# A change to a kernel

A Trainium2 kernel in raw Bass. Each change is traced through the code before it is run; then its result is given, and at the end why.

## The inputs

From the reference program:

~~~python
D_MODEL = 1024
BATCH = 1
SEQ = 256
DEPTH = 2
HEAD_DIM = 64
N_MIX_HEADS = D_MODEL // HEAD_DIM
A_Q_HEADS = N_MIX_HEADS // 2
A_KV_HEADS = 2
B_Q_HEADS = N_MIX_HEADS - A_Q_HEADS
B_KV_HEADS = 2
MIX_WIDTH = (A_Q_HEADS + B_Q_HEADS) * HEAD_DIM
QA_W = A_Q_HEADS * HEAD_DIM
KVA_W = A_KV_HEADS * HEAD_DIM
QB_W = B_Q_HEADS * HEAD_DIM
KVB_W = B_KV_HEADS * HEAD_DIM
IN_WIDTH = QA_W + 2 * KVA_W + QB_W + 2 * KVB_W
SPLITS = [QA_W, QA_W + KVA_W, QA_W + 2 * KVA_W, QA_W + 2 * KVA_W + QB_W,
          QA_W + 2 * KVA_W + QB_W + KVB_W]
BLOCK = 128
WINDOW = 128
GRID_W = 64
ROPE_THETA = 10000.0
ROPE_FREQS = HEAD_DIM // 4
PEER_HEADS = 8
PEER_NKEYS = 128
PEER_EXPERTS = PEER_NKEYS * PEER_NKEYS
PEER_DKEY = 256
PEER_TOPK = 16
PEER_CHUNK = 128
DEEPNORM_ALPHA = (2.0 * DEPTH) ** 0.25
DEEPNORM_BETA = (8.0 * DEPTH) ** -0.25
LN_EPS = 1e-5
RMS_EPS = 1e-6
NEG_INF = -1e30
DEPTH_2 = 1
MEM_LEN = 256
CONV_WIDTH = D_MODEL // 2
CONV_K = 3
ATT_HEADS = 8
KV_GROUPS = 2
def setup_inputs(seed=0):
    out = dict(first_inputs(seed))
    for name, value in second_inputs(seed + 1).items():
        if name != "x":
            out[name + "_2"] = value
    return out
def setup_inputs(seed=0):
    import zlib
    import numpy as np
    out = dict(_drawn_inputs(seed))
    spreads = {}
    factors = {'qn_g': 8.0,
     'kn_g': 7.188,
     'sink': 8.0,
     'gn_a_g': 3.714,
     'gn_b_g': 5.013,
     'pe_kc_2': 7.963}
    for name, (base, spread) in spreads.items():
        noise = np.random.default_rng([zlib.crc32(name.encode()), seed]).standard_normal(out[name].shape)
        drawn = base * np.exp(spread * noise) if base else spread * noise
        out[name] = __import__('jax').numpy.asarray(drawn.astype(out[name].dtype))
    for name, factor in factors.items():
        out[name] = (out[name] * factor).astype(out[name].dtype)
    return out
~~~

## The kernel

This version passes the check below. Parts that the changes do not touch are left out, as marked.

~~~python
import math
import numpy as np
import concourse.bass as bass
from concourse import mybir
from contextlib import ExitStack
P = 128
D = 1024
S = 256
DEPTH = 2
KB = D // P
TT = S // P
HD = 64
CW = 256
# ... lines 14 to 16 left out
QW = CHUNK // 4
# ... lines 18 to 23 left out
N_CONV, N_PROJ2 = 6, 6
# ... lines 25 to 36 left out
def build(nc, A, out):
    F32, U32, I32, F32R = mybir.dt.float32, mybir.dt.uint32, mybir.dt.int32, mybir.dt.float32r
    ALU, ACT, AX = mybir.AluOpType, mybir.ActivationFunctionType, mybir.AxisListType
    MUL, ADD, SUB, MAX = ALU.mult, ALU.add, ALU.subtract, ALU.max
    ctx = ExitStack()
    with ctx:
        def sb(name, shape, dt=F32):
            return ctx.enter_context(nc.sbuf_tensor(name, shape, dt))
        def sem(name):
            return ctx.enter_context(nc.semaphore(name))
# ... lines 47 to 60 left out
        wh = sb("wh", [P, 4, QW], F32R)
        wl = sb("wl", [P, 4, QW], F32R)
        xh = sb("xh", [P, KB, S], F32R)
        xl = sb("xl", [P, KB, S], F32R)
        gains0 = sb("gains0", [P, 2, D])
        gains1 = region(4352, 2, D)
        gains2 = region(10240, 1, D)
# ... lines 68 to 111 left out
        PS = ctx.enter_context(nc.psum_tensor("PS", [P, 8, 512], F32))
# ... lines 113 to 117 left out
        parts_ready = [sem(f"parts_ready{q}") for q in range(4)]
        parts_free = [sem(f"parts_free{q}") for q in range(4)]
# ... lines 120 to 124 left out
        src_ready = sem("src_ready")
# ... lines 126 to 130 left out
        gain_in = [sem(f"gain_in{s}") for s in range(4)]
        gain_free = [sem(f"gain_free{s}") for s in (0, 1)]
        consts_in = [sem(f"consts_in{i}") for i in range(24)]
# ... lines 134 to 137 left out
        arena_free = sem("arena_free")
# ... lines 139 to 167 left out
        ang_ready, trig_ready = sem("ang_ready"), sem("trig_ready")
# ... lines 169 to 171 left out
        pcT_ready, cmp_exp = sem("pcT_ready"), sem("cmp_exp")
        var2_ready, std2_ready = sem("var2_ready"), sem("std2_ready")
        silu_done, act_used = sem("silu_done"), sem("act_used")
        out_ready, out_done = sem("out_ready"), sem("out_done")
        sq_src, sq_done = sem("sq_src"), sem("sq_done")
        acc_seen = sem("acc_seen")
        dve_lows_done = sem("dve_lows_done")
        x_in = sem("x_in")
        dve_own, act_own, pool_own = sem("dve_own"), sem("act_own"), sem("pool_own")
        proj = region(0, TT, 1536)
        qkr = region(3072, TT, 640)
        tmp1 = region(28672, TT, D)
        tmp2 = region(30720, TT, D)
# ... lines 185 to 209 left out
        rope2 = region(12948, 2, 3, HD)
        angs = region(13332, 8, 96)
        pos_f = region(14100, 3)
        invf = region(14103, 32)
# ... lines 214 to 227 left out
        posv = region(16290, 3)
# ... lines 229 to 252 left out
        def _(sp):
            def stream(src, n):
                with sp.Fori(0, n // 2) as i:
                    for s in (0, 1):
                        sp.wait_ge(chunk_free[s], 2)
                        sp.sem_inc(chunk_free[s], -2)
                        sp.dma_start(ring[:, s, :], src(2 * i + s)).then_inc(chunk_in[s], 16)
            def load(src, s):
                sp.wait_ge(chunk_free[s], 2)
                sp.sem_inc(chunk_free[s], -2)
                sp.dma_start(ring[:, s, :], src).then_inc(chunk_in[s], 16)
            def gain(at, *rows, block2=False):
                sp.wait_ge(gain_free[at], 1)
                sp.sem_inc(gain_free[at], -1)
                dst = (gains0, gains1, gains2)[at + block2 * at]
                for i, g in enumerate(rows):
                    sp.dma_start(dst[:, i, 0:g.shape[-1]],
                                 g.partition_broadcast(P)).then_inc(gain_in[2 * at + i], 16)
# ... lines 271 to 273 left out
            for l in range(DEPTH):
                for s in (0, 1):
                    load(A["w_in"][l, s], s)
                sp.wait_ge(arena_free, 1)
                sp.sem_inc(arena_free, -1)
                sp.dma_start(memr[:, :, :], A["mem_2"][0].rearrange("(t p) d -> p t d", p=P)).then_inc(mem_in, 16)
                sp.dma_start(gainm[:, :], A["norm_mem_2"].partition_broadcast(P)).then_inc(memgain_in, 16)
# ... lines 281 to 342 left out
                with sp.Fori(0, N_BACK) as i:
# ... lines 344 to 347 left out
                for s in (0, 1):
                    load_v(NPAIR - 4 + s, s)
                gain(1, A["ln2_g"][l], A["ln2_b"][l])
# ... lines 351 to 357 stand in the diff
                    (peT[:, :, :], A["pe_2"]), (convw[:, :, :], A["conv_2"]),
                    (w2k[:, :, :, :], A["w2_2"]), (invf[:, :], A["c_invf"].partition_broadcast(P)))):
                sp.dma_start(dst, src).then_inc(consts_in[i], 16)
            sp.dma_start(pos_f[:, :].bitcast(I32), A["pos_2"]).then_inc(consts_in[8], 16)
            stream(lambda c: A["w_in_2"][2 + c], N_CONV + N_PROJ2 - 2)
            gain(0, A["norm_attn_out_2"])
            stream(lambda c: A["w1_2"][c], 8)
            gain(1, A["norm_mix_post_2"], block2=True)
# ... lines 366 to 390 left out
        def _(pool):
            def own(ins):
                ins.then_inc(pool_own, 1)
                pool.wait_ge(pool_own, 1)
                pool.sem_inc(pool_own, -1)
# ... lines 396 to 408 left out
            def power(n, at=0):
                pool.wait_ge(var_ready, 1)
                pool.sem_inc(var_ready, -1)
                pool.tensor_tensor(rstd[:, at:at + n], ve[:, at:at + n], mhalf[:, :].to_broadcast([P, n]),
                                   ALU.pow).then_inc(rstd_ready, 1)
            power(TT)
            def low(s, q, parts=3):
                pool.wait_ge(high_ready[q], 1)
                pool.sem_inc(high_ready[q], -1)
                part = pool.tensor_tensor(wl[:, q, :], ring[:, s, q * QW:(q + 1) * QW],
                                          wh[:, q, :].bitcast(F32), SUB)
                if q < parts - 1:
                    part.then_inc(parts_ready[q], 1)
                else:
                    own(part)
                    pool.sem_inc(parts_ready[q], 1)
                    pool.sem_inc(chunk_free[s], parts - 2)
            def chunk(s, parts=3):
                for q in range(parts):
                    low(s, q, parts)
# ... lines 429 to 437 left out
            for l in range(DEPTH):
# ... lines 439 to 449 left out
                for q in (0, 1):
                    pool.wait_ge(high_ready[q], 1)
                    pool.sem_inc(high_ready[q], -1)
                    pool.tensor_tensor(wl[:, q, :], ring[:, 0, q * QW:(q + 1) * QW],
                                       wh[:, q, :].bitcast(F32), SUB).then_inc(parts_ready[0] if q == 0 else pool_own, 1)
                pool.wait_ge(pool_own, 1)
                pool.sem_inc(pool_own, -1)
                pool.sem_inc(parts_ready[1], 1)
# ... lines 458 to 477 left out
                def kv_lows(s, q0):
                    for q in (q0, q0 + 1):
# ... lines 480 to 483 left out
                        if q < 3:
                            part.then_inc(parts_ready[q], 1)
                        else:
                            own(part)
                            pool.sem_inc(parts_ready[3], 1)
# ... lines 489 to 494 left out
                power(16)
                kv_lows(0, 2)
                power(4, 16)
                kv_lows(1, 0)
                power(4, 24)
# ... lines 500 to 507 stand in the diff
                    low(0, q, 4)
                power(TT)
                low(0, 3, 4)
                low_rest(N_WQ, 4)
                pool.sem_inc(pool_lows_done, 1)
                with pool.Fori(0, N_ROUTE // 2):
                    for s in (0, 1):
                        for q in (0, 2):
                            pool.wait_ge(high_ready[q], 1)
                            pool.sem_inc(high_ready[q], -1)
                            pool.tensor_tensor(wl[:, q, :], ring[:, s, q * QW:(q + 1) * QW],
                                               wh[:, q, :].bitcast(F32), SUB).then_inc(
# ... lines 520 to 522 left out
                        pool.sem_inc(parts_ready[2], 1)
# ... lines 524 to 548 left out
        def _(pe):
# ... lines 550 to 559 left out
            def to_xT(src):
                for t in range(TT):
                    pe.wait_ge(src_ready, 1)
                    pe.sem_inc(src_ready, -1)
                    transposes(2 + t, act_full, [(ps2(2 + t)[:, k * P:(k + 1) * P], src[:, t, k * P:(k + 1) * P])
                                                 for k in range(KB)])
            def xh_in(t):
                pe.wait_ge(xh_ready[t], 1)
                pe.sem_inc(xh_ready[t], -1)
# ... lines 569 to 613 stand in the diff
            def chunks(n, first, f, full):
                first(full)
                f(1, full)
                with pe.Fori(0, n // 2 - 1):
                    for s in (0, 1):
                        f(s, full)
            def rows_by_chunk(s, full, width=CW):
                pe.wait_ge(slot_free[s], 1)
                pe.sem_inc(slot_free[s], -1)
                for q in range(4):
                    pe.wait_ge(parts_ready[q], 1)
                    pe.sem_inc(parts_ready[q], -1)
# ... lines 626 to 631 left out
                    if q < 3:
                        last.then_inc(parts_free[q], 1)
                last.then_inc(full[s], 1)
            def chunk_by_cols(s, full):
                pe.wait_ge(slot_free[s], 1)
                pe.sem_inc(slot_free[s], -1)
                for q in range(4):
                    pe.wait_ge(parts_ready[q], 1)
                    pe.sem_inc(parts_ready[q], -1)
# ... lines 641 to 646 left out
                    if q < 3:
                        last.then_inc(parts_free[q], 1)
# ... lines 649 to 653 left out
            def weigh(begin=False, end=False):
                for j in range(2):
                    pe.wait_ge(wst_ready[j], 1)
                    pe.sem_inc(wst_ready[j], -1)
                    for c in range(2):
                        q = 2 * j + c
                        pe.wait_ge(parts_ready[q], 1)
                        pe.sem_inc(parts_ready[q], -1)
# ... lines 662 to 666 left out
                        if c == 0:
                            last.then_inc(parts_free[q], 1)
# ... lines 669 to 716 left out
            for l in range(DEPTH):
# ... lines 718 to 722 left out
                def turn_mem():
                    for t in range(TT):
                        pe.wait_ge(src_ready, 1)
                        pe.sem_inc(src_ready, -1)
# ... lines 727 to 729 left out
                pe.wait_ge(src_ready, 1)
                pe.sem_inc(src_ready, -1)
# ... lines 732 to 746 left out
                def kv_quarter(i):
# ... lines 748 to 755 left out
                    pe.wait_ge(parts_ready[q], 1)
                    pe.sem_inc(parts_ready[q], -1)
                    for b in range(2):
                        for k in range(2):
                            for j, (w, x) in enumerate(((wh, xh), (wh, xl), (wl, xh))):
                                cols = w[:, q, k * CW:(k + 1) * CW]
                                rows = x[:, 2 * q + k, :]
                                if l == 0:
                                    cols, rows = rows, cols
# ... lines 765 to 823 left out
                pe.wait_ge(src_ready, 1)
                pe.sem_inc(src_ready, -1)
# ... lines 826 to 846 left out
            pe.wait_ge(src_ready, 1)
            pe.sem_inc(src_ready, -1)
# ... lines 849 to 868 left out
            pe.wait_ge(src_ready, 1)
            pe.sem_inc(src_ready, -1)
# ... lines 871 to 893 left out
            pe.wait_ge(src_ready, 1)
            pe.sem_inc(src_ready, -1)
# ... lines 896 to 915 left out
            pe.wait_ge(src_ready, 1)
            pe.sem_inc(src_ready, -1)
# ... lines 918 to 930 left out
            for t in range(TT):
                pe.wait_ge(src_ready, 1)
                pe.sem_inc(src_ready, -1)
# ... lines 934 to 960 left out
        def _(act):
            def high(s, q):
                if q == 0:
                    act.wait_ge(chunk_in[s], 16)
                    act.sem_inc(chunk_in[s], -16)
# ... lines 966 to 972 stand in the diff
                    between()
                def chunk(c, s, later=True):
                    for q in range(3):
                        high(s, q)
                    if result:
                        result(c - 1, 1 - s)
# ... lines 979 to 987 stand in the diff
                        chunk(2 * i + 2, 0)
                if n % 2 == 0:
                    chunk(n - 1, 1)
                if result:
                    result(n - 1, (n - 1) % 2)
                if following:
                    for q in range(4):
                        high(n % 2, q)
                if late:
                    late(n - 2, n % 2)
                    late(n - 1, 1 - n % 2)
            def evac(s, dst, src, parts=None):
                act.wait_ge(act_full[s], 1)
                act.sem_inc(act_full[s], -1)
                if parts is not None:
                    act.sem_inc(parts_free[3], 1)
                act.activation(dst, src, ACT.Copy).then_inc(slot_free[s], 1)
# ... lines 1005 to 1011 left out
            def squares(src):
                act.wait_ge(sq_src, 1)
                act.sem_inc(sq_src, -1)
                act.activation(tmp2[:, 0, :], src, ACT.Square, accum_out=mv[:, 0, 0:1]).then_inc(sq_done, 1)
            def squares_to_xT():
                squares(h[:, 0, :])
                to_xT()
            def halves(s):
                return PS[:, 2 * s:2 * s + 2, 0:CW]
            def attention(units, scale, sink=lambda u: False, turned=None, beside=None):
                def exps(u):
# ... lines 1023 to 1025 left out
                    for r in range(4):
                        src = shf[:, u % 2, r, :] if raw is None else ps2(u % 2)[:, r * S:(r + 1) * S]
# ... lines 1028 to 1042 left out
                for u in range(units):
                    half = turned and u + 1 == units // 2
# ... lines 1045 to 1058 left out
            act.dma_start(qkg[:, :, :], A["qk_g"].partition_broadcast(P)).then_inc(consts_in[20], 16)
            act.dma_start(sinks[:, :, :], A["sink"].partition_broadcast(P)).then_inc(consts_in[21], 16)
            for q in range(4):
                act.sem_inc(parts_free[q], 1)
            act.sem_inc(kv_free, 1)
            for l in range(DEPTH):
# ... lines 1065 to 1075 left out
                def kv_done(u):
                    c = u // 2
                    if u % 2:
                        act.wait_ge(kv_full, 1)
                        act.sem_inc(kv_full, -1)
                        act.sem_inc(parts_free[3], 1)
# ... lines 1082 to 1112 left out
                def expert(c, s, j, first=False, kept=False):
                    act.wait_ge(act_full[j], 1)
                    act.sem_inc(act_full[j], -1)
                    act.sem_inc(parts_free[2 * j + 1], 1)
# ... lines 1117 to 1170 left out
                def cast(buf, j, first=False):
                    act.wait_ge(gated_ready[j], 1)
                    act.sem_inc(gated_ready[j], -1)
                    if not first:
                        act.wait_ge(wst_used[j], 1)
                        act.sem_inc(wst_used[j], -1)
                        act.sem_inc(parts_free[2 * j + 1], 1)
# ... lines 1178 to 1187 left out
                with act.Fori(0, N_BACK + 1):
                    for k in range(4):
                        weights(k % 2, back[k])
                for k in range(2):
                    weights(k, back[k])
                for j in range(2):
# ... lines 1194 to 1201 stand in the diff
                act.activation(angs[:, 7, :], angs[:, 3, :], ACT.Sin).then_inc(trig_ready, 1)
            def raw_out():
# ... lines 1204 to 1210 stand in the diff
            act.activation(gate[:, :, :], gate[:, :, :], ACT.Exp, scale=-1.0).then_inc(gate_exp, 1)
            for kv in range(2):
                act.wait_ge(act_full[kv], 1)
                act.sem_inc(act_full[kv], -1)
                act.sem_inc(chunk_free[1], 2)
                act.activation(hid[0:2 * NCMP, kv, :], PS[0:2 * NCMP, 2 * kv, 0:CW],
# ... lines 1217 to 1238 left out
            def silu(c, s):
                act.wait_ge(act_full[s], 1)
                act.sem_inc(act_full[s], -1)
                act.sem_inc(parts_free[3], 1)
# ... lines 1243 to 1255 left out
        def _(dve):
            def own(ins):
                ins.then_inc(dve_own, 1)
                dve.wait_ge(dve_own, 1)
                dve.sem_inc(dve_own, -1)
            def bc(ap, *shape):
                return ap.to_broadcast([P, *shape])
            def power(n, scale, eps, sums):
                dve.tensor_scalar(ve[:, 0:n], sums, scale, eps, MUL, ADD).then_inc(var_ready, 1)
                dve.wait_ge(rstd_ready, 1)
                dve.sem_inc(rstd_ready, -1)
            def layer_norm(src, dst, at, taken=None, to=src_ready):
# ... lines 1268 to 1275 left out
                dve.tensor_scalar(ve[:, 0:TT], mv[:, :, 1], 1.0, 1e-5, MUL, ADD).then_inc(var_ready, 1)
                for i in range(2):
                    dve.wait_ge(gain_in[2 * at + i], 16)
                    dve.sem_inc(gain_in[2 * at + i], -16)
                g = (gains0, gains1)[at]
                for t in range(TT):
                    own(dve.scalar_tensor_tensor(tmp2[:, t, :], src[:, t, :], mv[:, t, 0:1], g[:, 0, :], SUB, MUL))
                    if t == 0:
                        dve.wait_ge(rstd_ready, 1)
                        dve.sem_inc(rstd_ready, -1)
                    part = dve.scalar_tensor_tensor(dst[:, t, :], tmp2[:, t, :], rstd[:, t:t + 1], g[:, 1, :], MUL, ADD)
# ... lines 1287 to 1293 stand in the diff
                                             scale=1.0, scalar=0.0, op0=MUL, op1=ADD, accum_out=mv[:, t, 0:1])
                own(dve.engine_nop())
                power(TT, 1.0 / width, 1e-6, mv[:, :, 0])
                dve.wait_ge(gain_in[2 * at], 16)
                dve.sem_inc(gain_in[2 * at], -16)
                for t in range(TT):
                    part = dve.scalar_tensor_tensor(dst[:, t, 0:width], src[:, t, 0:width], rstd[:, t:t + 1],
                                                    (gains0, gains2)[at][:, 0, 0:width], MUL, MUL)
                    if ready:
                        part.then_inc(src_ready, 1)
                own(dve.engine_nop())
                dve.sem_inc(gain_free[at], 1)
            def sum_of_squares(src, t, to):
                dve.tensor_tensor_reduce(out=tmp2[:, t, 0:src.shape[-1]], in0=src, in1=src, scale=1.0, scalar=0.0,
                                         op0=MUL, op1=ADD, accum_out=to)
            def ask_power(sums):
                dve.tensor_scalar(ve[:, 0:TT], sums, 1.0 / D, 1e-6, MUL, ADD).then_inc(var_ready, 1)
            def power_in():
                dve.wait_ge(rstd_ready, 1)
                dve.sem_inc(rstd_ready, -1)
            def gain_of(at):
                dve.wait_ge(gain_in[2 * at], 16)
                dve.sem_inc(gain_in[2 * at], -16)
                return (gains0, gains2)[at][:, 0, :]
            def residual_rows(at):
                g = gain_of(at)
                for c in range(4):
                    s, cols = c % 2, slice(CW * c, CW * (c + 1))
                    if c:
                        low(s, 3)
                    take_rows(s)
                    own(dve.tensor_copy(o_all[:, :, cols], PS[:, 2 * s:2 * s + 2, 0:CW]))
# ... lines 1326 to 1332 left out
                    dve.tensor_tensor(o_all[:, :, cols], o_all[:, :, cols],
                                      bc(g[:, cols].unsqueeze(1), TT, CW), MUL)
                own(dve.engine_nop())
                dve.sem_inc(gain_free[at], 1)
                power_in()
                for t in range(TT):
                    part = dve.scalar_tensor_tensor(h[:, t, :], o_all[:, t, :], rstd[:, t:t + 1], h[:, t, :], MUL, ADD)
                    if t == 0:
                        part.then_inc(sq_src, 1)
                own(dve.engine_nop())
            def rms_shared(dst, at):
                sum_of_squares(h[:, 1, :], 1, mv[:, 1, 0:1])
                own(dve.engine_nop())
                dve.wait_ge(sq_done, 1)
                dve.sem_inc(sq_done, -1)
                ask_power(mv[:, :, 0])
                low(0, 3)
                g = gain_of(at)
                own(dve.tensor_tensor(dst[:, 0, :], h[:, 0, :], g, MUL))
                power_in()
                dve.tensor_scalar(dst[:, 0, :], dst[:, 0, :], rstd[:, 0:1], None, MUL).then_inc(src_ready, 1)
                dve.scalar_tensor_tensor(dst[:, 1, :], h[:, 1, :], rstd[:, 1:2], g, MUL, MUL).then_inc(src_ready, 1)
                own(dve.engine_nop())
                dve.sem_inc(gain_free[at], 1)
            def residual_out(at):
                g = gain_of(at)
# ... lines 1359 to 1366 left out
                for t in range(TT):
                    dve.scalar_tensor_tensor(h[:, t, :], o_all[:, t, :], rstd[:, t:t + 1], h[:, t, :],
                                             MUL, ADD).then_inc(out_ready, 1)
            def take_rows(s):
                dve.wait_ge(dve_full[s], 1)
                dve.sem_inc(dve_full[s], -1)
                dve.sem_inc(parts_free[3], 1)
            def low(s, q, freed=1):
                dve.wait_ge(high_ready[q], 1)
                dve.sem_inc(high_ready[q], -1)
                part = dve.tensor_tensor(wl[:, q, :], ring[:, s, q * QW:(q + 1) * QW],
                                         wh[:, q, :].bitcast(F32), SUB)
                if q < 3:
                    part.then_inc(parts_ready[q], 1)
                else:
                    own(part)
                    dve.sem_inc(parts_ready[3], 1)
                    dve.sem_inc(chunk_free[s], freed)
# ... lines 1385 to 1420 left out
            def shift(u, s, scale, biased=None, sink=None):
# ... lines 1422 to 1433 left out
                if sink is not None:
                    dve.tensor_tensor(snk[:, u % 4, :], sink, mx[:, b, :], SUB).then_inc(sinkarg_ready, 1)
# ... lines 1436 to 1439 left out
            for s in (0, 1):
                dve.sem_inc(gain_free[s], 1)
# ... lines 1442 to 1444 left out
            dve.sem_inc(x_in, -16)
            layer_norm(h, h, 0)
            for i in (20, 21):
# ... lines 1448 to 1459 stand in the diff
                                    ).then_inc(slot_free[c % 2], 1)
                def values_of(ab):
                    at = 640 if ab == 0 else 1408
# ... lines 1463 to 1467 left out
                dve.sem_inc(src_ready, 1)
# ... lines 1469 to 1474 left out
                if l == 0:
                    for t in range(TT):
                        dve.tensor_tensor_reduce(out=tmp2[:, t, :], in0=memr[:, t, :], in1=memr[:, t, :],
                                                 scale=1.0, scalar=0.0, op0=MUL, op1=ADD, accum_out=mv[:, t, 0:1])
# ... lines 1479 to 1484 stand in the diff
                dve.wait_ge(memgain_in, 16)
                dve.sem_inc(memgain_in, -16)
                for t in range(TT):
                    dve.scalar_tensor_tensor(memr[:, t, :], memr[:, t, :], rstdm[:, t:t + 1], gainm,
                                             MUL, MUL).then_inc(src_ready, 1)
                def qk_squares(lo, hi):
                    qk = proj[:, :, lo:hi]
                    sq = tmp1[:, :, lo:hi]
                    own(dve.tensor_tensor(sq, qk, qk, MUL))
                    own(dve.tensor_reduce(ve[:, 0:20].rearrange("p (t h) -> p t h", t=TT)[:, :, lo // HD:hi // HD],
                                          sq.rearrange("p t (h d) -> p t h d", d=HD), AX.X, ADD))
# ... lines 1496 to 1502 stand in the diff
                qk_squares(512, 640)
                dve.tensor_scalar(ve2[:, :], ve[:, 0:20], 1.0 / HD, 1e-6, MUL, ADD).then_inc(var_ready, 1)
                values_of(0)
# ... lines 1506 to 1521 left out
                def finish(u, s):
# ... lines 1523 to 1541 left out
                    if u > 2:
                        own(dve.engine_nop())
                        c = slice(k, k + 4) if u > 3 else slice(0, 16)
                        dve.tensor_scalar(ve[:, c], ve[:, c], 1.0 / HD, 1e-6, MUL, ADD).then_inc(var_ready, 1)
                def late(u):
# ... lines 1547 to 1559 left out
                    if g:
                        part.then_inc(src_ready, 1)
                dve.wait_ge(gain_in[2], 16)
                dve.sem_inc(gain_in[2], -16)
                attention(8, first, finish, mem_lows, late, kv_lows)
                dve.sem_inc(gain_free[1], 1)
                low(0, 3)
                low_xT()
                for i in range(N_O // 2):
                    for s in (0, 1):
# ... lines 1570 to 1573 left out
                        dve.scalar_tensor_tensor(h[:, :, c], h[:, :, c], ALPHA,
                                                 PS[:, 2 * s:2 * s + 2, 0:CW], MUL,
                                                 ADD).then_inc(dve_own, 1)
# ... lines 1577 to 1687 left out
                dve.sem_inc(src_ready, 1)
# ... lines 1689 to 1733 left out
                def gated(c, buf, arrived, n, j):
                    if j == 0:
                        dve.wait_ge(arrived, n)
                        dve.sem_inc(arrived, -n)
                    a = buf[:, j * S:(j + 1) * S]
                    dve.tensor_tensor(a, a, arena[:, bass.ts(2 * c + j, S)], MUL).then_inc(gated_ready[j], 1)
                def stage(buf, j):
                    dve.wait_ge(cast_ready[j], 1)
                    dve.sem_inc(cast_ready[j], -1)
                    dve.tensor_tensor(wst[1][:, j, :], buf[:, j * S:(j + 1) * S], wst[0][:, j, :].bitcast(F32),
                                      SUB).then_inc(wst_ready[j], 1)
# ... lines 1745 to 1764 left out
                with dve.Fori(0, N_BACK) as i:
                    for k in range(4):
                        weights(k % 2, back[k], reloaded(4 * i + k + 1, (k + 1) % 4), acts_used[k])
# ... lines 1768 to 1819 stand in the diff
                    take_rows(s)
                    dve.tensor_copy(proj2[:, :, bass.ds(512 * i + 256 * s, 256)],
                                    PS[:, 2 * s:2 * s + 2, 0:CW]).then_inc(slot_free[s], 1)
            own(dve.engine_nop())
            dve.sem_inc(src_ready, 1)
# ... lines 1825 to 1828 left out
            dve.tensor_copy(proj2[:, :, 1024:1024 + CW], PS[:, 0:2, 0:CW]).then_inc(slot_free[0], 1)
# ... lines 1830 to 1861 left out
            dve.sem_inc(src_ready, 1)
# ... lines 1863 to 1894 left out
            dve.sem_inc(src_ready, 1)
# ... lines 1896 to 1920 left out
            for t, s in ((0, 1), (1, 0)):
# ... lines 1922 to 1926 left out
                dve.tensor_tensor(o_all[:, t, 0:512].rearrange("p (h d) -> p h d", d=HD),
                                  PS[:, 2 * s, :].rearrange("p (h d) -> p h d", d=HD),
                                  bc(dn_c[:, t, :].unsqueeze(2), 8, HD), MUL).then_inc(slot_free[s], 1)
            own(dve.engine_nop())
            dve.sem_inc(src_ready, 1)
# ... lines 1932 to 2040 left out
def layout(x):
    a = dict(shape_constants())
    heads = lambda at: [at + HD * i + j for i in PERM for j in range(HD)]
    cols = heads(768) + list(range(1280, 1536)) + heads(0) + list(range(512, 768))
# ... lines 2045 to 2061 left out
    cols = list(range(1536)) + heads(1536) + list(range(2048, w.shape[1]))
# ... lines 2063 to 2088 left out
~~~

## The check

Each version is built for the chip and then run in the instruction-level simulator with its race detector on. The run must end, and the outputs must be finite and agree with the reference within bounds. A version can fail by a data race, a semaphore race, a deadlock, NaN or inf, wrong values, a read of memory that it has not written, or a refusal by the build. The simulator fills memory that was never written with NaN and refuses most reads of bytes that still belong to an earlier tile. The race detector takes semaphore waits and drains, with what follows from them, as order. Queue order serves between TensorE's matmuls and transposes, except in the row-tile case below; on another engine it does not order a compute instruction's write after an earlier compute instruction's read, whatever the distance. It also counts as data races, when nothing orders them, two engines on one PSUM bank and 32-partition quadrant, reads included; two matmuls from different row tiles of one tiling mode into one bank and quadrant; and two Pool instructions in which different Q7 cores both read or both write the same 16 partitions, the cores being counted from each operand's start partition. A wait on an engine's compute instruction covers its earlier compute instructions. Most reads of SBUF or PSUM bytes last written under another tensor's name are refused, padding included.

## Change 1, to the kernel above

~~~diff
--- before.py
+++ after.py
@@ -351,7 +351,7 @@
             stream(lambda c: A["w_in_2"][c], 2)
             sp.wait_ge(arena_free, 1)
             sp.sem_inc(arena_free, -1)
-            gain(1, A["norm_mix_pre_2"], block2=True)
+            sp.dma_start(gains2[:, 0, :], A["norm_mix_pre_2"].partition_broadcast(P)).then_inc(gain_in[2], 16)
             for i, (dst, src) in enumerate((
                     (causal[:, :, :], A["c_causal"]), (cmpbias[:, :, :], A["c_cmpbias"]),
                     (cmpmask[:, :, :], A["c_cmpmask"]), (hmask[:, :], A["c_hmask"]),
@@ -500,8 +500,8 @@
                 kv_lows(1, 2)
                 power(4, 20)
                 low(0, 0)
+                power(4, 28)
                 low(0, 1)
-                power(4, 28)
                 low(0, 2)
                 low_rest(N_O)
                 for q in range(3):
@@ -569,45 +569,57 @@
             def first_rows(full):
                 pe.wait_ge(slot_free[0], 1)
                 pe.sem_inc(slot_free[0], -1)
-                for t in range(TT):
-                    xh_in(t)
-                    for q in range(4):
-                        if t == 0:
-                            pe.wait_ge(parts_ready[q], 1)
-                            pe.sem_inc(parts_ready[q], -1)
-                        for k in range(2):
-                            for i, w in enumerate((wh, wl)):
-                                pe.matmul(PS[:, t, 0:CW], xh[:, 2 * q + k, t * P:(t + 1) * P],
-                                          w[:, q, k * CW:(k + 1) * CW], start=q + k + i == 0, stop=False)
+                def high(t, q):
+                    for k in range(2):
+                        for i, w in enumerate((wh, wl)):
+                            pe.matmul(PS[:, t, 0:CW], xh[:, 2 * q + k, t * P:(t + 1) * P],
+                                      w[:, q, k * CW:(k + 1) * CW], start=q + k + i == 0, stop=False)
+                xh_in(0)
+                for q in range(4):
+                    pe.wait_ge(parts_ready[q], 1)
+                    pe.sem_inc(parts_ready[q], -1)
+                    high(0, q)
+                xh_in(1)
+                for q in range(2):
+                    high(1, q)
                 for t in range(TT):
                     pe.wait_ge(slot_free[2 + t], 1)
-                    for q in range(4):
+                for q in range(4):
+                    if q > 1:
+                        high(1, q)
+                    for t in range(TT):
                         for k in range(2):
                             last = pe.matmul(PS[:, t, 0:CW], xl[:, 2 * q + k, t * P:(t + 1) * P],
                                              wh[:, q, k * CW:(k + 1) * CW], start=False, stop=q + k == 4)
-                        if t and q < 3:
-                            last.then_inc(parts_free[q], 1)
+                    if q < 3:
+                        last.then_inc(parts_free[q], 1)
                 last.then_inc(full[0], 1)
             def first_cols(full):
                 pe.wait_ge(slot_free[0], 1)
                 pe.sem_inc(slot_free[0], -1)
-                for t in range(TT):
-                    xh_in(t)
-                for q in range(4):
+                def cols(b, k):
+                    return slice(k * CW + b * P, k * CW + (b + 1) * P)
+                def high(q):
                     pe.wait_ge(parts_ready[q], 1)
                     pe.sem_inc(parts_ready[q], -1)
                     for b in range(2):
                         for k in range(2):
                             for i, w in enumerate((wh, wl)):
-                                pe.matmul(PS[:, b, 0:S], w[:, q, k * CW + b * P:k * CW + (b + 1) * P],
-                                          xh[:, 2 * q + k, :], start=q + k + i == 0, stop=False)
+                                pe.matmul(PS[:, b, 0:S], w[:, q, cols(b, k)], xh[:, 2 * q + k, :],
+                                          start=q + k + i == 0, stop=False)
+                for t in range(TT):
+                    xh_in(t)
+                for q in range(2):
+                    high(q)
                 for t in range(TT):
                     pe.wait_ge(slot_free[2 + t], 1)
                 for q in range(4):
+                    if q > 1:
+                        high(q)
                     for b in range(2):
                         for k in range(2):
-                            last = pe.matmul(PS[:, b, 0:S], wh[:, q, k * CW + b * P:k * CW + (b + 1) * P],
-                                             xl[:, 2 * q + k, :], start=False, stop=q + k == 4)
+                            last = pe.matmul(PS[:, b, 0:S], wh[:, q, cols(b, k)], xl[:, 2 * q + k, :], start=False,
+                                             stop=q + k == 4)
                     if q < 3:
                         last.then_inc(parts_free[q], 1)
                 last.then_inc(full[0], 1)
@@ -966,7 +978,8 @@
                 act.wait_ge(parts_free[q], 1)
                 act.sem_inc(parts_free[q], -1)
                 act.activation(wh[:, q, :], ring[:, s, q * QW:(q + 1) * QW], ACT.Copy).then_inc(high_ready[q], 1)
-            def high_parts(n, between=None, result=None, peel=0, late=None, following=False):
+            def high_parts(n, between=None, result=None, peel=0, late=None, following=False,
+                           mid=None):
                 for q in range(4):
                     high(0, q)
                 if between:
@@ -979,9 +992,11 @@
                     high(s, 3)
                     if late and later:
                         late(c - 2, s)
-                if peel:
-                    chunk(1, 1, False)
-                    chunk(2, 0)
+                for i in range(peel):
+                    chunk(2 * i + 1, 1, i > 0)
+                    chunk(2 * i + 2, 0)
+                if mid:
+                    mid()
                 if n > 2:
                     with act.Fori(peel, (n - 1) // 2) as i:
                         chunk(2 * i + 1, 1)
@@ -1194,8 +1209,7 @@
                     act.wait_ge(wst_used[j], 1)
                     act.sem_inc(wst_used[j], -1)
                     act.sem_inc(parts_free[2 * j + 1], 1)
-            def to_xT_and_trig():
-                squares_to_xT()
+            def trig():
                 act.wait_ge(ang_ready, 1)
                 act.sem_inc(ang_ready, -1)
                 act.activation(angs[:, 6, :], angs[:, 2, :], ACT.Sin)
@@ -1204,7 +1218,7 @@
                 for t in range(TT):
                     evac(t, kcvT[:, :, t * P:(t + 1) * P], ps2(t)[:, 0:2 * P].rearrange("p (k n) -> p k n", k=2))
                 act.drain().then_inc(evac_done, 1)
-            high_parts(N_CONV + N_PROJ2 - 2, to_xT_and_trig)
+            high_parts(N_CONV + N_PROJ2 - 2, squares_to_xT, peel=2, mid=trig)
             high_parts(2, raw_out)
             act.wait_ge(gate_arg, 1)
             act.sem_inc(gate_arg, -1)
@@ -1287,7 +1301,8 @@
                     if to is src_ready or t == 0:
                         part.then_inc(to, 1)
                 own(dve.engine_nop())
-                dve.sem_inc(gain_free[at], 1)
+                if to is src_ready:
+                    dve.sem_inc(gain_free[at], 1)
             def rms_norm(src, dst, at, width=D, ready=True):
                 for t in range(TT):
                     dve.tensor_tensor_reduce(out=tmp2[:, t, 0:width], in0=src[:, t, 0:width], in1=src[:, t, 0:width],
@@ -1448,12 +1463,13 @@
                 dve.wait_ge(consts_in[i], 16)
                 dve.sem_inc(consts_in[i], -16)
             for l in range(DEPTH):
-                dve.sem_inc(arena_free, 1)
+                if l == 0:
+                    dve.sem_inc(arena_free, 1)
                 low(0, 3)
                 low_xT()
                 def take_proj(c):
                     at = (3 + c) % N_IN * CW
-                    if c:
+                    if 0 < c < 4:
                         low(c % 2, 3)
                     take_rows(c % 2)
                     dve.tensor_copy(proj[:, :, at:at + CW], PS[:, 2 * (c % 2):2 * (c % 2) + 2, 0:CW]
@@ -1479,6 +1495,7 @@
                     own(dve.engine_nop())
                     dve.tensor_scalar(rstdm[:, :], mv[:, :, 0], 1.0 / D, 1e-6, MUL, ADD).then_inc(memvar_ready, 1)
                 take_proj(3)
+                low(0, 3)
                 if l == 0:
                     dve.wait_ge(memrstd_ready, 1)
                     dve.sem_inc(memrstd_ready, -1)
@@ -1496,7 +1513,7 @@
                 own(dve.engine_nop())
                 qk_squares(0, 256)
                 take_proj(4)
-                own(dve.engine_nop())
+                low(1, 3)
                 qk_squares(256, 512)
                 take_proj(5)
                 own(dve.engine_nop())
@@ -1768,52 +1785,57 @@
                 for k in range(5):
                     weights(k % 2, back[k % 4], reloaded(4 * N_BACK + k + 1, (k + 1) % 4),
                             acts_used[k] if k < 2 else None)
+                own(dve.engine_nop())
+                dve.sem_inc(arena_free, 1)
                 weights(1, back[1])
                 dve.sem_inc(dve_lows_done, 1)
                 dve.wait_ge(acc_ready, 1)
                 dve.sem_inc(acc_ready, -1)
                 layer_norm(acc, h, 1, None, src_ready if l + 1 < DEPTH else sq_src)
-            dve.sem_inc(arena_free, 1)
             rms_shared(tmp1, 1)
             low_xT()
-            for i in range(9):
-                dve.wait_ge(consts_in[i], 16)
-            own(dve.tensor_copy(posv[:, :], pos_f[:, :].bitcast(I32)))
             a3 = angs[:, :, :].rearrange("p q (a f) -> p q a f", a=3)
-            own(dve.tensor_tensor(a3[:, 0, :, :], bc(posv[:, :].unsqueeze(2), 3, 32),
-                                  bc(invf[:, :].unsqueeze(1), 3, 32), MUL))
-            magic = 1.5 * 2.0 ** 23
-            own(dve.tensor_scalar(angs[:, 1, :], angs[:, 0, :], 1 / (2 * math.pi), magic, MUL, ADD))
-            own(dve.tensor_scalar(angs[:, 1, :], angs[:, 1, :], magic, None, SUB))
-            c1 = 6.28125
-            c2 = round((2 * math.pi - c1) * 2 ** 20) / 2 ** 20
-            c3 = 2 * math.pi - c1 - c2
-            for at, (src, c) in enumerate(((0, c1), (2, c2), (3, c3))):
-                own(dve.scalar_tensor_tensor(angs[:, 2 + at, :], angs[:, 1, :], -c, angs[:, src, :], MUL, ADD))
-            pi = float(np.float32(3.1415925))
-            own(dve.tensor_scalar(angs[:, 2, :], angs[:, 4, :], pi, -pi, ALU.min, MAX))
-            own(dve.tensor_scalar(angs[:, 3, :], angs[:, 4, :], math.pi / 2, None, ADD))
-            own(dve.tensor_scalar(angs[:, 5, :], angs[:, 3, :], math.pi, -2 * math.pi, ALU.is_gt, MUL))
-            own(dve.tensor_tensor(angs[:, 3, :], angs[:, 3, :], angs[:, 5, :], ADD))
-            own(dve.tensor_scalar(angs[:, 3, :], angs[:, 3, :], pi, -pi, ALU.min, MAX))
-            dve.sem_inc(ang_ready, 1)
-            dve.wait_ge(trig_ready, 1)
-            dve.sem_inc(trig_ready, -1)
-            for half in range(2):
-                c = slice(32 * half, 32 * half + 32)
-                dve.tensor_copy(rope2[:, 0, :, c], a3[:, 7, :, :])
-                dve.tensor_scalar(rope2[:, 1, :, c], a3[:, 6, :, :], 1.0 if half else -1.0, None, MUL)
-            own(dve.engine_nop())
+            def reduced_angles():
+                for i in range(9):
+                    dve.wait_ge(consts_in[i], 16)
+                own(dve.tensor_copy(posv[:, :], pos_f[:, :].bitcast(I32)))
+                own(dve.tensor_tensor(a3[:, 0, :, :], bc(posv[:, :].unsqueeze(2), 3, 32),
+                                      bc(invf[:, :].unsqueeze(1), 3, 32), MUL))
+                magic = 1.5 * 2.0 ** 23
+                own(dve.tensor_scalar(angs[:, 1, :], angs[:, 0, :], 1 / (2 * math.pi), magic, MUL, ADD))
+                own(dve.tensor_scalar(angs[:, 1, :], angs[:, 1, :], magic, None, SUB))
+                c1 = 6.28125
+                c2 = round((2 * math.pi - c1) * 2 ** 20) / 2 ** 20
+                c3 = 2 * math.pi - c1 - c2
+                for at, (src, c) in enumerate(((0, c1), (2, c2), (3, c3))):
+                    own(dve.scalar_tensor_tensor(angs[:, 2 + at, :], angs[:, 1, :], -c, angs[:, src, :], MUL, ADD))
+            def angles():
+                pi = float(np.float32(3.1415925))
+                own(dve.tensor_scalar(angs[:, 2, :], angs[:, 4, :], pi, -pi, ALU.min, MAX))
+                own(dve.tensor_scalar(angs[:, 3, :], angs[:, 4, :], math.pi / 2, None, ADD))
+                own(dve.tensor_scalar(angs[:, 5, :], angs[:, 3, :], math.pi, -2 * math.pi, ALU.is_gt, MUL))
+                own(dve.tensor_tensor(angs[:, 3, :], angs[:, 3, :], angs[:, 5, :], ADD))
+                own(dve.tensor_scalar(angs[:, 3, :], angs[:, 3, :], pi, -pi, ALU.min, MAX))
+                dve.sem_inc(ang_ready, 1)
+            def tables():
+                dve.wait_ge(trig_ready, 1)
+                dve.sem_inc(trig_ready, -1)
+                for half in range(2):
+                    c = slice(32 * half, 32 * half + 32)
+                    dve.tensor_copy(rope2[:, 0, :, c], a3[:, 7, :, :])
+                    dve.tensor_scalar(rope2[:, 1, :, c], a3[:, 6, :, :], 1.0 if half else -1.0, None, MUL)
+                own(dve.engine_nop())
             def take_conv(s, at):
                 take_rows(s)
                 dve.tensor_copy(convT[:, at, :], PS[:, 2 * s:2 * s + 2, 0:S]).then_inc(slot_free[s], 1)
-            take_conv(0, slice(0, 2))
-            low(1, 3)
-            take_conv(1, slice(2, 4))
-            with dve.Fori(1, N_CONV // 2) as i:
-                for s in (0, 1):
-                    low(s, 3)
-                    take_conv(s, bass.ds(4 * i + 2 * s, 2))
+            beside = {1: reduced_angles, 2: angles}
+            for c in range(N_CONV):
+                if c:
+                    low(c % 2, 3)
+                if c in beside:
+                    beside[c]()
+                take_conv(c % 2, slice(2 * c, 2 * c + 2))
+            tables()
             with dve.Fori(0, (N_PROJ2 - 2) // 2) as i:
                 for s in (0, 1):
                     low(s, 3)
~~~

### Trace

1. The diff in order.
- SP: `gain(1, A["norm_mix_pre_2"], block2=True)` becomes a bare DMA into `gains2` with `.then_inc(gain_in[2], 16)`.
- Pool: `power(4, 28)` moves ahead of `low(0, 1)`.
- PE: `first_rows` and `first_cols` put the high products of q 2 and 3 after the `slot_free[2 + t]` waits (banks 0 and 1, `parts_ready`, `parts_free`).
- ACT: `high_parts` gains `mid` and a looped `peel`; `trig` runs in `mid`.
- DVE: `layer_norm` raises `gain_free[at]` only if `to is src_ready`; `arena_free` is raised once before the layers and inside each layer ahead of the last `weights` and the `layer_norm`; `low(0, 3)` and `low(1, 3)` leave `take_proj`; the angle work is spread over the conv chunks.

2. Pool. Is the order of `var_ready` requests kept? `power(4, 20)` still precedes `power(4, 28)`, with `low(0, 0)` between them as before. Only `low(0, 1)` now comes later, and it feeds `parts_ready[1]`. DVE's `attention` lines that lead to the request are left out, so a cycle through them cannot be formed from the print. No finding.

3. PE `first_rows`. Bank t=0 gets q=0..3 high, bank t=1 gets q=0,1 high; both slots are awaited; then q=0 low on both banks, q=1 low on both, high(1,2), low q=2, high(1,3), low q=3. `start` is true only at q=k=i=0, once per bank and first in it. `stop=q + k == 4` holds at q=3, k=1, the last matmul of each bank. `parts_free[q]` sits on the t=1 low matmul, which follows every use of part q, since matmuls complete in order. This closes.

4. PE `first_cols`. q=0,1 high, then low 0, low 1, high 2, low 2, high 3, low 3. Could waiting for slots before `parts_ready[2]` deadlock? The slots depend on `xl` being formed. In the callers behind `rms_shared`, DVE does `low(0, 3)` before `low_xT()`, which needs `high_ready[3]`, and ACT gives this in the first four `high(0, q)` calls without any part being freed by this chunk; for `peer_wq` Pool does all four lows. Nothing there needs PE to take part 2. The slice `cols(b, k)` equals the old one. This closes.

5. ACT peel. n=10, peel=2: chunks 1,2 then 3,4, then `mid`, then `Fori(2, 4)` gives 5,6 and 7,8, then `chunk(9, 1)`. All ten are covered. With peel=1 the pair is `chunk(1, 1, False)`, `chunk(2, 0)`, as before.
`trig` waits for `ang_ready`, which DVE raises in `angles()` at c=2. To reach c=2 DVE needs chunks 0 to 2 high; ACT has issued chunks up to 4 before stopping. Chunk 4's `high(0, 3)` needs `parts_free[3]` from DVE's take of chunk 3. DVE reaches that after `angles()` and without `trig_ready`; `tables()` stands after c=5. For c=5 DVE needs chunk 5's highs, issued after `trig`, whose wait was already satisfied at c=2. No cycle.

6. DVE `take_proj`. Lows run for c=1,2,3 inside, then `low(0, 3)` for chunk 4 and `low(1, 3)` for chunk 5: five plus the one before the loop, six in all. Does the dropped `engine_nop` before `qk_squares(256, 512)` leave the projection copy unordered? `low(1, 3)` has q=3 and ends in `own(part)`; the check says that a wait on an engine's compute instruction covers its earlier compute instructions, so the copy into `proj` is complete. This closes.

7. Count of `arena_free`. Raises: one at l=0, one at each layer's end, three in all. SP takes it at l=0, l=1 and before the `gains2` DMA, three. Balanced. The `own(dve.engine_nop())` before it covers DVE's earlier arena reads, `gated` among them. The inside of `weights` is left out.

8. Count of `gain_free[1]`. In the last layer `layer_norm(acc, h, 1, None, sq_src)` no longer raises it and the bare DMA no longer takes it. `rms_shared(tmp1, 1)` raises it afterwards for the later `gain(1, ..., block2=True)`. The count balances, but the old wait also did a second job: it held the `gains2` DMA until the `layer_norm` had consumed `gain_in[2]`.

9. Who may now meet the waits on `gain_in[2]`? In layer 1 SP issues `gain(1, A["ln2_g"][l], A["ln2_b"][l])`: `ln2_g` gives +16 to `gain_in[2]`, `ln2_b` +16 to `gain_in[3]`. SP then streams two chunks of `w_in_2`, takes `arena_free`, and issues the `gains2` DMA, +16 to `gain_in[2]` again.
DVE does, in order: `dve.sem_inc(arena_free, 1)`, `weights(1, back[1])`, `wait_ge(acc_ready, 1)`, then inside `layer_norm` `dve.wait_ge(gain_in[2 * at + i], 16)` with at=1, i=0, and `sem_inc(..., -16)`.
The release of `arena_free` comes before that wait, so the new DMA can be in flight while DVE has not yet passed it.

10. Does something else order them? The SP waits between the two DMAs are on `chunk_free` and `arena_free`. DVE's release of `arena_free` does not follow a wait for the `ln2_g` DMA, since the only printed wait for it is in the `layer_norm` itself. The DMA engine page of the Trainium skill says that DMAs of one issuing engine are not ordered in completion, and that two in flight on one semaphore can let a wait pass on the wrong one's increments. So `gain_in[2]` may go 0, 16, 32 before DVE's wait, or reach 16 by a mixture, with `gains1` not landed. The -16 also falls unordered against the second +16.
`acc_ready` comes from the matmul side and says nothing about either DMA. The wait on `gain_in[3]` comes only after the one on `gain_in[2]`. Nothing printed closes it.

11. Are the bytes themselves at risk? `gains2` is region 10240 to 11264, `gains1` 4352 to 6400: disjoint. What remains is the ambiguous wait. Other constants' places are partly left out.

12. Weighing. The PE, ACT, count and `low` changes close. The one fault is the shared `gain_in[2]`: a wait in the last layer's `layer_norm` that either of two unordered DMA increments can meet. It stands in the ordering graph on every schedule, so the race detector is expected to report a semaphore race, before any value is compared.

Verdict before the run: it fails with a semaphore race (chance of passing: 6 in 100).

### Result

The version failed with a semaphore race.

~~~text
SemaphoreRace: DVE (I-15446) waits for semaphore $138 gain_in2 >= 16, which can be met by SP (I-682) (incremented it to 16) and also by SP (I-699) (incremented it to 32): on hardware the wait may pass after either.
~~~

## Trying a fix

Steps 9 and 10 found this: DVE's I-15446 is the layer-1 `layer_norm` wait, SP's I-682 the `ln2_g` DMA, I-699 the `gains2` DMA. The latter needs its own count; `memgain_in` is spent by both layers before `arena_free` is raised.

~~~diff
--- before.py
+++ after.py
@@ -352,5 +352,5 @@
             sp.wait_ge(arena_free, 1)
             sp.sem_inc(arena_free, -1)
-            sp.dma_start(gains2[:, 0, :], A["norm_mix_pre_2"].partition_broadcast(P)).then_inc(gain_in[2], 16)
+            sp.dma_start(gains2[:, 0, :], A["norm_mix_pre_2"].partition_broadcast(P)).then_inc(memgain_in, 16)
             for i, (dst, src) in enumerate((
                     (causal[:, :, :], A["c_causal"]), (cmpbias[:, :, :], A["c_cmpbias"]),
@@ -1327,7 +1327,9 @@
                 dve.wait_ge(rstd_ready, 1)
                 dve.sem_inc(rstd_ready, -1)
-            def gain_of(at):
-                dve.wait_ge(gain_in[2 * at], 16)
-                dve.sem_inc(gain_in[2 * at], -16)
+            def gain_of(at, arrived=None):
+                if arrived is None:
+                    arrived = gain_in[2 * at]
+                dve.wait_ge(arrived, 16)
+                dve.sem_inc(arrived, -16)
                 return (gains0, gains2)[at][:, 0, :]
             def residual_rows(at):
@@ -1356,5 +1358,5 @@
                         part.then_inc(sq_src, 1)
                 own(dve.engine_nop())
-            def rms_shared(dst, at):
+            def rms_shared(dst, at, arrived=None):
                 sum_of_squares(h[:, 1, :], 1, mv[:, 1, 0:1])
                 own(dve.engine_nop())
@@ -1363,5 +1365,5 @@
                 ask_power(mv[:, :, 0])
                 low(0, 3)
-                g = gain_of(at)
+                g = gain_of(at, arrived)
                 own(dve.tensor_tensor(dst[:, 0, :], h[:, 0, :], g, MUL))
                 power_in()
@@ -1793,5 +1795,5 @@
                 dve.sem_inc(acc_ready, -1)
                 layer_norm(acc, h, 1, None, src_ready if l + 1 < DEPTH else sq_src)
-            rms_shared(tmp1, 1)
+            rms_shared(tmp1, 1, memgain_in)
             low_xT()
             a3 = angs[:, :, :].rearrange("p q (a f) -> p q a f", a=3)
~~~

The layer-1 `layer_norm` wait can then be met only by `ln2_g`. DVE's -16 on `memgain_in` precedes its `arena_free` raise, so the new +16 follows it, and `rms_shared` takes it. The next +16 on `gain_in[2]` waits for `gain_free[1]`, raised after that. No semaphore is added. A hidden fault remains possible: the constants now land before the last `weights` and `layer_norm`, and their places and the body of `weights` are left out. Chance of passing: 80 in 100.

The patched version passed the check.

The run confirms that the patched version passes this check; it was not run on a chip. The patch cures the fault, adds no order and gives up no part of the change, though `memgain_in` now serves two kinds of load. Two phrases are too strong: the raise of `arena_free` under `if l == 0:` precedes both layers' takes of `memgain_in`, and "now land before" should be can land before. The forecast says that it rests on left-out lines for the constants.

## Why change 1 failed

A semaphore's count does not tell which DMA raised it. The Trainium skill's page on DMA bandwidth and descriptors says that two DMAs in flight on one semaphore can mix their partial increments, so a wait for 16 may pass before the first has fully landed. A chip could therefore pass the wait on `gain_in[2]` before the `ln2_g` load has fully landed. No run shows the `ln2_g` load landing that late.

Before the change two orders protected these lines: `gain` waited on `gain_free[1]`, and the third raise of `arena_free` stood after the layer loop. Both followed the last `layer_norm`.

The trace in hindsight. The cause was found before the run: step 8 saw that the dropped `gain_free[1]` wait had a second job, and steps 9 and 10 followed both increments to DVE's wait. Recounted: `arena_free` has three raises and three takes, and `low` covers six chunks in each layer's input projection.

Step 1 is wrong in two details: in `first_rows` only bank 1 has its high products of q 2 and 3 after the slot waits, as step 3 says, and the first `arena_free` raise stands inside the loop at l=0, as step 7 says. Step 8 names only the `gain_free[1]` wait and misses that the old place of the `arena_free` raise gave the same order. Steps 2 and 7 rested partly on left-out lines of `attention` and `weights`. The patched version keeps the PE, ACT, Pool, `low` and `arena_free` changes, so the result settles those doubts under this check.

To carry over. When a semaphore wait that held back a DMA is dropped, or the raise it waits for is moved earlier, check whether it also kept that DMA's completion increment behind the wait on an earlier DMA that uses the same semaphore, even if the destinations are disjoint. If it did, and that wait still counts only the earlier DMA, some other order must put the increment after that wait or after the increments which that wait counts, or the DMA needs a semaphore on which this holds.
